# A change to a kernel

A Trainium2 kernel in raw Bass. Each change is traced through the code before it is run; then its result is given, and at the end why.

## The inputs

From the reference program:

~~~python
D_MODEL = 2048
BATCH = 1
SEQ = 256
DEPTH = 1
MEM_LEN = 256
MEM_HEADS = 4
MEM_HEAD_DIM = D_MODEL // MEM_HEADS
SC_W = D_MODEL // 4
SC_K = 3
RW_HEAD_DIM = 64
RW_W = D_MODEL // 4
RW_HEADS = RW_W // RW_HEAD_DIM
RW_LORA_W = 96
RW_LORA_A = 96
RW_LORA_G = 256
RW_DECAY_SCALE = math.exp(-0.5)
RW_LN_EPS = 64e-5
RET_HEADS = 4
RET_DK = 128
RET_DV = 2 * RET_DK
RET_CHUNK = 128
RET_LN_EPS = 1e-5
NSA_HEADS = 8
NSA_KV_HEADS = 2
NSA_DH = 64
NSA_GROUP = NSA_HEADS // NSA_KV_HEADS
CMP_LEN = 32
CMP_STRIDE = 16
CMP_HIDDEN = 256
SEL_BLOCK = 64
SEL_TOP = 16
WINDOW = 512
Q_BLOCK = 128
FFN_DIM = 5632
FFN_K = 3
ROPE_THETA = 10000.0
EPS = 1e-6
N_BRANCH = 4
SC_SIZES = (SC_W, SC_W, SC_W)
RW_SIZES = (RW_W, RW_W, RW_W, RW_LORA_W, RW_LORA_A, RW_LORA_G)
RET_SIZES = (RET_HEADS * RET_DK, RET_HEADS * RET_DK, RET_HEADS * RET_DV, RET_HEADS * RET_DV)
NSA_SIZES = (NSA_HEADS * NSA_DH,) + (NSA_KV_HEADS * NSA_DH,) * 6 + (NSA_HEADS * 3,)
GATE_SIZES = (D_MODEL,) * N_BRANCH
~~~

The reference program's inputs, by name, type and shape:

~~~text
x: float32 [1, 256, 2048]
mem: float32 [1, 256, 2048]
positions: int32 [1, 256]
ln_mix_pre: float32 [1, 2048]
ln_mix_post: float32 [1, 2048]
ln_mem_q: float32 [1, 2048]
ln_mem_kv: float32 [1, 2048]
ln_mem_post: float32 [1, 2048]
ln_ffn_pre: float32 [1, 2048]
ln_ffn_post: float32 [1, 2048]
w_in: float32 [1, 2048, 16088]
sc_conv: float32 [1, 3, 512]
rw_mu: float32 [1, 1984]
rw_w0: float32 [1, 512]
rw_w2: float32 [1, 96, 512]
rw_a0: float32 [1, 512]
rw_a2: float32 [1, 96, 512]
rw_g2: float32 [1, 256, 512]
rw_k_k: float32 [1, 512]
rw_k_a: float32 [1, 512]
rw_r_k: float32 [1, 8, 64]
rw_lnx_g: float32 [1, 512]
rw_lnx_b: float32 [1, 512]
nsa_cmp_pos: float32 [1, 2, 32, 64]
nsa_cmp_w1: float32 [1, 2, 2048, 256]
nsa_cmp_w2: float32 [1, 2, 256, 64]
w_branch: float32 [1, 2560, 2048]
w_out: float32 [1, 2048, 2048]
mem_wq: float32 [1, 2048, 2048]
mem_wkv: float32 [1, 2048, 4096]
mem_wo: float32 [1, 2048, 2048]
ffn_w_up: float32 [1, 2048, 11264]
ffn_conv_w: float32 [1, 3, 11264]
ffn_conv_b: float32 [1, 11264]
ffn_w_down: float32 [1, 5632, 2048]
~~~

## The kernel

This version passes the check below. Parts that the changes do not touch are left out, as marked.

~~~python
import math
from contextlib import ExitStack
import numpy as np
import concourse.bass as bass
from concourse import mybir
D = 2048
T = 256
P = 128
KT = D // P
MEM_HEADS, MEM_DH = 4, 512
RW_TILES, RW_CH = 4, 64
NCH = T // RW_CH
# ... lines 13 to 15 left out
NCMP = (T - 32) // 16 + 1
# ... lines 17 to 23 left out
def constant_columns():
    p = np.arange(P)
    i = np.arange(P)[None, :]
    cols = {}
# ... lines 28 to 31 left out
    cols["rot128"] = rot
    rot = np.zeros((P, P))
# ... lines 34 to 36 left out
    cols["rot64"] = rot
    cols["ones64"] = (p[:, None] // 64 == i // 64).astype(float)
    cols["ones128"] = np.ones((P, P))
    for g in range(2):
        cols[f"dup{g}"] = (p[:, None] == 64 * g + i % 64).astype(float)
    s, t = (p % 64)[:, None], np.arange(64)[None, :]
    cols["strict"] = (s < t).astype(float)
    cols["incl"] = (s <= t).astype(float)
    for n in range(6):
        b = 1 << n
# ... lines 47 to 52 stand in the diff
    cols["cmp_neg"] = np.where(seen, 0.0, NEG)
    cols["cmp_seen"] = seen.astype(float)
    cols["inv_ret"] = (1.0 / 10000.0 ** np.linspace(0.0, 1.0, 64))[p % 64][:, None]
    cols["inv_nsa"] = (10000.0 ** (-np.arange(0, 64, 2) / 64.0))[p % 32][:, None]
    return cols
def decay_table():
    d = np.arange(T)[None, :] - np.arange(P)[:, None]
    out = []
    for h in range(RET_HEADS):
        lg = math.log(1.0 - 2.0 ** (-5.0 - h))
        dec = np.where(d >= 0, np.exp(np.maximum(d, 0) * lg), 0.0) * 128 ** -0.5
        out += [dec, dec[:, :P]]
    return np.concatenate(out, 1).astype(np.float32)
def build_constants():
    cols = constant_columns()
    at, out = {}, 0
    for k, v in cols.items():
        at[k] = (out, v.shape[1])
        out += v.shape[1]
    return np.concatenate([v for v in cols.values()], 1).astype(np.float32), at
# ... lines 73 to 76 left out
VEC_AT = {}
for _n, _c in VEC:
    VEC_AT[_n] = (sum(c for _, c in VEC[:len(VEC_AT)]), _c)
NVEC = sum(c for _, c in VEC)
GROUPS, GROUP_CHUNKS = 4, 21
MIX = ([("rw", i) for i in (4, 5, 6, 7, 0, 1, 2, 3, 8, 9, 10, 11)] + [("zw", 0), ("za", 0), ("rw", 12), ("rw", 13)]
       + [("sc", i) for i in range(12)] + [("kv", i) for i in range(6)] + [("cmp", i) for i in range(4)]
       + [("q", i) for i in range(4)]
       + [("rq", i) for i in range(4)] + [("rk", i) for i in range(4)] + [("rv", i) for i in range(8)]
       + [("rg", i) for i in range(8)])
M_GATES = len(MIX)
for _g in range(GROUPS):
    MIX += [("gate", 16 * _g + i) for i in range(16)] + [("br", 5 * _g + i) for i in range(5)]
NMIX = len(MIX)
# ... lines 91 to 97 stand in the diff
          (14, 16, P, ("rw", 13)))
SCALED = [("shift", 0), ("shift", 1), ("shift", 2), ("shift", 3), ("shift", 4), ("sc", 0), ("sc", 1), ("sc", 2), ("sc", 3),
          ("kv", 0), ("kv", 1), ("q", 0), ("rq", 0), ("rk", 0), ("rg", 0), ("rg", 1)]
SCALED = {key: n + 1 for n, key in enumerate(SCALED)}
def split_at(m, h):
    return 2 * m + h + 1 if m >= 2 else 2 * h + m + 1
M_WOUT = NMIX
# ... lines 105 to 119 left out
def program(nc, A, const_dram, decay_dram, const_at, out):
    f32, i32 = mybir.dt.float32, mybir.dt.int32
    ALU, ACT, AX = mybir.AluOpType, mybir.ActivationFunctionType, mybir.AxisListType
    MUL, ADD, SUB, MAX, MIN = ALU.mult, ALU.add, ALU.subtract, ALU.max, ALU.min
    ctx = ExitStack()
    with ctx:
        def sb(name, shape, dt=f32):
            return ctx.enter_context(nc.sbuf_tensor(name, shape, dt))
        sems = {}
        def sem(name):
            if name not in sems:
                sems[name] = ctx.enter_context(nc.semaphore(name))
            return sems[name]
# ... lines 133 to 145 left out
        def partr(a, *dims):
            return part(a, *dims, dt=mybir.dt.float32r)
        raw = part(0, 2, 2, 8, P)
        wsplit = [partr(8192, 2, 8, P), partr(10240, 2, 8, P), partr(4096, 2, 8, P), partr(6144, 2, 8, P)]
        H = partr(12288, KT, 2 * T)
        trig = part(20480, 2, 2, T)
        cross = part(21504, 2, T)
        gsig = part(22016, T)
        arena = part(22272, 27600)
        def cc(name):
            a, n = const_at[name]
            return cst[:, a:a + n]
        def vv(name, i=0, n=1, rows=P):
            a, _ = VEC_AT[name]
            return vec[0:rows, a + i:a + i + n]
        def slab(a, n, t=None):
            ap = arena[:, a:a + n]
            return ap if t is None else ap.rearrange("p (i t) -> p i t", t=t)
        bank = ctx.enter_context(nc.psum_tensor("bank", [P, 2, 512], f32))
        big = bank[:, :, 0:T]
        sm = ctx.enter_context(nc.psum_tensor("sm", [P, 6, 512], f32))
        A0 = 22272
# ... lines 168 to 170 left out
        posf, posi = slab(23056, 256), part(A0 + 23312, T, dt=i32)
        zp = slab(0, 4112, 257)
        Z = slab(4112, 4096, T)
        sA = [slab(1024 * i, 1024) for i in range(4)]
        sB = [slab(8208 + 1024 * i, 1024) for i in range(4)]
        QR = slab(12304, 2048).rearrange("p (g two t) -> p g two t", two=2, t=64)
        sD = [slab(14352 + 1024 * i, 1024) for i in range(2)]
        sE = [slab(16400 + 1024 * i, 1024) for i in range(3)]
        scb = slab(19472, 1536).rearrange("p (b s t) -> p b s t", b=2, t=T)
        sct = slab(21008, 256)
        kvr = slab(21264, 1536, T)
        qn = slab(23056, 1024, T)
        kx = slab(24080, 2048).rearrange("p (b g h t) -> p b g h t", b=2, g=2, h=2)
        lora = slab(24080, 2048, 512)
        obr_sc = slab(26128, 1024, T)
        cw2k, cw2v = slab(27152, 256, P), slab(27408, 128, 64)
        vtok = slab(6160, 512).rearrange("p (b s c) -> p b s c", b=2, s=2)
# ... lines 188 to 194 stand in the diff
        sig, cs, dW = sA[0:3]
        aa = slab(21264, 1024)
        gl, kk, tmp, bonus = sB
        Bd, Cd = sD
        Zr, Zk, Zv, Zl = [slab(4112 + 1024 * i, 1024) for i in range(4)]
# ... lines 200 to 207 left out
        hidK = small[:, 80:140].rearrange("p (k c) -> p k c", k=2)
# ... lines 209 to 220 left out
        rv = slab(12304, 2048).rearrange("p (s c) -> p s c", s=2)
# ... lines 222 to 254 left out
        def y_done(quad, n):
            return (sem("half_used"), 2 * (M_DOWN + 11 * quad + 10) + 2) if n else (sem("y_mm"), quad + 1)
        block = ctx.enter_context(nc.Block())
        @block.sync
        def _(sp):
            def load_x(q):
                sp.dma_start(xT[:, 4 * q:4 * q + 4, :], A["xT"][:, 4 * q:4 * q + 4, :]).then_inc(sem(f"x_loaded{q}"), 16)
            hl, split = [sem(f"half_loaded{i}") for i in range(4)], sem("lo_done")
            def load(m, w, at):
                cols = w.shape[1]
# ... lines 265 to 299 left out
            for j in range(KT):
                load(M_WOUT + j, A["w_out"][j], one)
                if j == 1:
                    sp.wait_ge(sem("half_used"), 2 * (M_WOUT - 3) + 2)
                    sp.dma_start(memn, A["memT"]).then_inc(sem("mem_loaded"), 16)
                if j == 3:
                    sp.wait_ge(sem("half_used"), 2 * (M_WOUT - 3) + 2)
# ... lines 307 to 322 left out
        def _(pe):
            outd, half_used, lo_done = sem("chunk_out"), sem("half_used"), sem("lo_done")
            def columns_of(pair, s):
                return bank[:, s, :] if pair == 0 else sm[:, 2 * pair - 2 + s, :]
            def token_half(n, h, s, x, k0, dst, first, last):
                w = wsplit[(2 * n + h) % 4].rearrange("p l k c -> p l (k c)").rearrange("p l (k c) -> p l k c", c=4 * P)
                pe.wait_ge(lo_done, 2 * n + h + 1)
                for j in range(2):
                    k = k0 + 2 * h + j
                    xh, xl = x[:, k, s * P:(s + 1) * P], x[:, k, T + s * P:T + (s + 1) * P]
                    pe.matmul(dst, xh, w[:, 0, j, :], start=first and h == 0 and j == 0, stop=False,
                              skip_group_check=True)
                    pe.matmul(dst, xh, w[:, 1, j, :], start=False, stop=False, skip_group_check=True)
                    mm = pe.matmul(dst, xl, w[:, 0, j, :], start=False, stop=last and h == 1 and j == 1,
                                   skip_group_check=True)
                return mm
            def retention_values(n, step):
# ... lines 340 to 345 left out
                for h, s in order:
                    if c == 0 and h == 0:
                        pe.wait_ge(outd, first - 1 + 4 * quad + s)
                    mm = token_half(n, h, s, H, 4 * c, bank[:, s, :], c == 0, c == 3)
                    if s == 1:
                        mm.then_inc(half_used, 1)
                    elif c == 3 and h == 1:
                        mm.then_inc(sem("rv_first"), 1)
            def gate_half(n, h):
                g, i = divmod(MIX[n][1], 16)
                unit, c = divmod(i, 4)
                for s in range(2):
                    if c == 0 and h == 0:
                        if g == 0 and unit == 0:
                            pe.wait_ge(outd, M_GATES - 1 + s)
# ... lines 361 to 368 left out
                    mm = token_half(n, h, s, H, 4 * c, columns_of(unit, s), c == 0, c == 3)
                mm.then_inc(half_used, 1)
            def branch_half(n, h):
                g, b = divmod(MIX[n][1], 5)
# ... lines 373 to 379 left out
                mm.then_inc(half_used, 1)
            def merged_turned(g):
                pe.wait_ge(sem("merged"), g + 1)
                for k in range(4):
                    for s in range(2):
                        c = k % 2 * T + s * P
# ... lines 386 to 391 stand in the diff
                    retention_values(n, h)
                    return
                if what == "gate":
                    gate_half(n, h)
                    return
# ... lines 397 to 406 stand in the diff
                for term in ("high", "low") if h == 0 else ("low", "high"):
# ... lines 408 to 422 stand in the diff
                w = wsplit[2 * n + q // 2]
                for k in range(4 * q, 4 * q + 4):
                    pe.matmul(bank[:, n, :], w[:, 0, k % 8, :], H[:, k, :], start=k == 0, stop=False, skip_group_check=True)
            def first_low(n, h):
                pe.wait_ge(lo_done, split_at(n, h))
                for k in range(8 * h, 8 * h + 8):
                    mm = pe.matmul(bank[:, n, T:2 * T], wsplit[2 * n + h][:, 1, k % 8, :], H[:, k, 0:T], start=False,
                                   stop=h == 1 and k == 15, skip_group_check=True)
                return mm
            at_half = [4]
            def go(n, h=0):
                while at_half[0] < 2 * n + h:
                    mix_half(*divmod(at_half[0], 2))
                    at_half[0] += 1
            def sumsq(src, need, first, done, tiles=KT):
                for k in range(tiles):
# ... lines 439 to 564 left out
            def nsa_dup():
                pe.wait_ge(sem("scaled"), SCALED["kv", 0])
# ... lines 567 to 570 left out
                mm.then_inc(sem("nsa_dup_mm"), 1)
            def nsa_rot_k():
                pe.wait_ge(sem("scaled"), SCALED["kv", 1])
# ... lines 574 to 591 left out
            def nsa_cmp_out():
                pe.wait_ge(sem("nsa_hid"), 1)
# ... lines 594 to 604 left out
            def nsa_rot_kc():
                pe.wait_ge(sem("nsa_ready"), 2)
                pe.matmul(sm[:, 4, 64:94], cc("rot64"), kc0, start=True, stop=True).then_inc(sem("nsa_rope_mm"), 1)
# ... lines 608 to 647 left out
            def unit_pv(u):
# ... lines 649 to 656 left out
                for h in range(2):
# ... lines 658 to 660 left out
                    mm = pe.matmul(sm[r, 4 + q % 2, P:T], vtok[:, b, 1, 64 * g:64 * g + 64],
                                   pT[:, 512 + h * P:512 + (h + 1) * P], start=False, stop=False,
                                   skip_group_check=True)
                if b == 1:
                    mm = pe.matmul(sm[:, 4 + q % 2, 0:T], vcx[:, g, :], pcT[:, q, :], start=False, stop=True,
                                   skip_group_check=True)
# ... lines 667 to 695 left out
            for q in range(4):
# ... lines 697 to 699 left out
                if q == 1:
                    first_low(0, 0).then_inc(half_used, 1)
            first_low(0, 1).then_inc(half_used, 1)
            first_low(1, 0).then_inc(half_used, 1)
            first_low(1, 1).then_inc(half_used, 1)
# ... lines 705 to 769 left out
            rw_chunk_b(2)
            go(37, 1)
            rw_chunk_c(2)
            go(38)
# ... lines 774 to 779 stand in the diff
            nsa_cmp_out()
            go(40)
            rw_mean()
            go(40, 1)
# ... lines 784 to 825 left out
            def low_products(m, h, at, x, k0, n, dst, stop):
                pe.wait_ge(lo_done, at(2, 2 * m + h + 1))
# ... lines 828 to 832 left out
            def products(m, at, x0, k0, n0, x1, k1, n1, dst, start=True, stop=True, split=None):
# ... lines 834 to 836 left out
                low_products(m, 0, at, x0, k0, n0, dst, False).then_inc(half_used, 1)
# ... lines 838 to 840 left out
                high_products(m, 1, at, x1, k1, n1, dst, False, stop).then_inc(half_used, 1)
# ... lines 842 to 847 left out
            def quarter(m, q, x):
                w, o, b = wsplit[(2 * m + q // 2) % 4], q % 2 * 4, bank[:, m % 2, :]
                pe.wait_ge(lo_done, 2 * m + q // 2 + 1)
# ... lines 851 to 856 left out
            def two_chunks(m, x, ready, base, between):
                pe.wait_ge(prod_out, m - R_OFF - 1)
                pe.wait_ge(ready, base + 2)
                half(m, 0, x, start=True).then_inc(half_used, 1)
# ... lines 861 to 868 left out
                quarter(m, 3, x).then_inc(half_used, 1)
                quarter(m + 1, 3, x).then_inc(half_used, 2)
# ... lines 871 to 874 left out
            def y_norm(value):
                pe.wait_ge(sem("y_acc"), value)
                pe.matmul(sm[:, 5, 0:T], cc("ones128"), acc, start=True, stop=True).then_inc(sem("norm_mm"), 1)
# ... lines 878 to 890 left out
            def values_half(quad, c, h, s):
# ... lines 892 to 895 left out
                pe.wait_ge(lo_done, 2 * m + h + 1)
# ... lines 897 to 903 left out
                if s != V_FIRST:
                    mm.then_inc(half_used, 1)
# ... lines 906 to 958 left out
            pe.matmul(sm[:, 5, 0:T], cc("ones128"), sq[:, 1, :], start=False, stop=True).then_inc(sem("norm_mm"), 1)
            for q in range(4):
                pe.wait_ge(sem("stream_split"), 12 + q + 1)
                for c in range(2):
# ... lines 963 to 965 left out
                    if q % 2 == 0:
                        pe.wait_ge(lo_done, 2 * m + q // 2 + 1)
                    w = wsplit[(2 * m + q // 2) % 4]
                    for k in range(4 * q, 4 * q + 4):
                        pe.matmul(bank[:, m % 2, :], w[:, 0, k % 8, :], X1[:, k, :], start=k == 0, stop=False,
                                  skip_group_check=True)
# ... lines 972 to 974 left out
                    if q == 1 and c == 0:
                        mm.then_inc(half_used, 1)
                    elif q == 3:
                        mm.then_inc(half_used, 1 + c)
# ... lines 979 to 986 left out
            def down_half(quad, c, h, s):
# ... lines 988 to 999 left out
                pe.wait_ge(lo_done, 2 * m + h + 1)
# ... lines 1001 to 1006 left out
                if s != FIRST:
                    mm.then_inc(half_used, 1)
# ... lines 1009 to 1023 left out
        def _(act):
            outd = sem("chunk_out")
            act.sem_inc(sem("prod_out"), 2)
            act.dma_start(vec[:, :], A["vec"]).then_inc(sem("gains_loaded"), 16)
            cp, idt = ACT.Copy, ACT.Identity
# ... lines 1029 to 1035 left out
            half_loaded, half_used = [sem(f"half_loaded{i}") for i in range(4)], sem("half_used")
            one = lambda k, v: v
            def high(m, h, at, n=8):
                act.wait_ge(half_loaded[2 * (m % 2) + h], at(8, 16 * (m // 2 + 1)))
                if m >= 2:
                    act.wait_ge(half_used, at(2, 2 * m + h - 3))
                act.activation(wsplit[(2 * m + h) % 4][:, 0, 0:n, :], raw[:, m % 2, h, 0:n, :], cp)                    .then_inc(sem("hi_done"), 1)
            def x_high(q):
                act.wait_ge(sem(f"x_loaded{q}"), 16)
                for k in range(4 * q, 4 * q + 4):
                    act.activation(H[:, k, 0:T], xT[:, k, :], cp, scale=vv("ln_mix_pre", k)).then_inc(sem("hsplit_high"), 1)
# ... lines 1047 to 1053 left out
            x_high(3)
            for q in range(4):
                act.activation(sq0[:, 4 * q:4 * q + 4, :], xT[:, 4 * q:4 * q + 4, :], ACT.Square) \
                   .then_inc(sem("x_sq"), 1)
# ... lines 1058 to 1064 stand in the diff
                    g, unit = i // 16, i // 4 % 4
                    if g == 0 and unit == 3:
                        act.wait_ge(sem("obr_split"), 1)
                    elif unit == 0:
                        act.wait_ge(sem("merged"), g)
                    for s in range(2):
                        z = bank[:, s, :] if unit == 0 else sm[:, 2 * unit - 2 + s, :]
# ... lines 1072 to 1082 stand in the diff
                    k, z = divmod(at_half[0], 2)
                    at_half[0] += 1
                    if z == 0:
                        if k:
                            high(k + 1, 1, one)
                    else:
                        high(k + 2, 0, one)
                        mix_cross(k)
            def trig_sin():
                act.wait_ge(sem("trig_arg"), 1)
                act.activation(trig[:, :, :, :], trig[:, :, :, :], ACT.Sin).then_inc(sem("trig_ready"), 1)
            def rw_kk():
                act.wait_ge(sem("rw_mixed"), 1)
                for i in range(4):
                    mm = act.activation(s4(kk)[:, i, :], s4(Zk)[:, i, :], cp, scale=vv("rw_k_k", i))
# ... lines 1098 to 1125 left out
            def rw_gout():
                act.wait_ge(sem("rw_g_mm"), 1)
                act.activation(gl, sm[:, 0:2, :].rearrange("p b t -> p (b t)"), cp).then_inc(sem("rw_g_out"), 1)
            def wide(b, w=64):
                return sm[:, b:b + 2, :].rearrange("p b (g t) -> p (b g) t", t=w)
            def rw_v_out():
                act.wait_ge(sem("rw_s_mm"), 4)
                act.activation(g16(Vt), wide(2), cp).then_inc(sem("rw_v_out"), 1)
            def rw_c_out():
                act.wait_ge(sem("rw_s_mm"), 6)
                act.activation(g16(Ct), wide(2), cp).then_inc(sem("rw_s4_out"), 1)
# ... lines 1137 to 1139 left out
            def rw_rhs_out(c):
                act.wait_ge(sem("rw_rhs_mm"), c + 1)
                act.activation(q2(X0), quad(0, 0), cp).then_inc(sem("rw_rhs_out"), 1)
            def rw_y_out(c):
                act.wait_ge(sem("rw_y_mm"), c + 1)
                for b in range(2):
                    mm = act.activation(g16(Yc).rearrange("p (i c) t -> p i c t", c=4)[:, 2 * b:2 * b + 2, c, :],
                                        sm[:, b, 128:256].rearrange("p (j t) -> p j t", t=64), cp)
# ... lines 1148 to 1154 left out
            def nsa_kx():
                act.wait_ge(sem("zeroed"), 5)
                act.wait_ge(sem("nsa_dupk_mm"), 1)
                for h in range(2):
                    r = slice(64 * h, 64 * h + 64)
                    for b in range(2):
                        mm = act.activation(kx[r, b, :, h, :], sm[r, 4 + b, :].rearrange("p (g t) -> p g t", g=2), cp)
                mm.then_inc(sem("nsa_kx"), 1)
            def nsa_vt():
# ... lines 1164 to 1170 stand in the diff
                    mm = act.activation(vcx[r, :, 64 * h:64 * h + 64],
# ... lines 1172 to 1185 stand in the diff
            def nsa_pcT():
                act.wait_ge(sem("nsa_cmpT_mm"), 1)
                act.activation(pcT, sm[0:64, 4:6, :].rearrange("p b (q t) -> p (b q) t", t=T), cp) \
                   .then_inc(sem("nsa_pcT"), 1)
# ... lines 1190 to 1200 left out
            def unit_pT(u):
# ... lines 1202 to 1205 left out
                act.activation(pT[:, 512:768], sm[:, 3, 0:256], cp).then_inc(sem("nsa_pT"), 1)
                if u % 2 == 0 and u:
                    unit_o(u // 2 - 1)
            def unit_o(q):
                act.wait_ge(sem("nsa_pv_mm"), 2 * q + 2)
                act.activation(obr_nsa[:, q, :], sm[:, 4 + q % 2, 0:T], cp).then_inc(sem("nsa_o"), 1)
            def obr_high(src, n, x, name, need):
                act.wait_ge(sem(name), need)
                act.activation(X2[:, x:x + n, 0:T], src, cp).then_inc(sem("obr_high"), 1)
# ... lines 1215 to 1313 left out
            def cross_out(m, at, b):
                act.wait_ge(half_used, at(2, 2 * m + 2))
                act.activation(cross[:, b, :], bank[:, b, T:2 * T], cp).then_inc(sem("cross_out"), 1)
# ... lines 1317 to 1365 left out
            def turned(h):
                act.wait_ge(sem("ma_T_mm"), h + 1)
                act.activation(pmT[:, h % 2].rearrange("p s t -> p (s t)"), sm[:, 2, :], cp).then_inc(sem("ma_pT"), 1)
# ... lines 1369 to 1372 left out
            def values_out(quad, n):
# ... lines 1374 to 1376 left out
                else:
                    act.wait_ge(half_used, 2 * (M_MV + 4 * quad + 3) + 2)
# ... lines 1379 to 1402 left out
            def y_weighted(k):
                act.activation(yT[:, k, :], yT[:, k, :], cp, scale=vv("ln_mem_post", k)).then_inc(sem("y_weighted"), 1)
# ... lines 1405 to 1413 left out
            for q in range(4):
                act.wait_ge(sem("res_ready"), 4 + q + 1)
                for k in range(4 * q, 4 * q + 4):
                    act.activation(X1[:, k, 0:T], res[:, k, :], cp, scale=vv("ln_ffn_pre", k)).then_inc(sem("res_high"), 1)
                act.activation(msq[:, 4 * q:4 * q + 4, :], res[:, 4 * q:4 * q + 4, :], ACT.Square).then_inc(sem("res_sq"), 1)
            w2, b0 = VEC_AT["ffn_conv_w"][0] + 176, VEC_AT["ffn_conv_b"][0]
            def ffn_group(i, first, g, head):
                def inner_high(p):
                    act.wait_ge(sem("ffn_product"), i * PAIR_STEP + (2 * first + p + 1))
                    gt = slice(p, p + 1) if head else bass.ds(i * PAIR_STEP + p, 1)
                    act.activation(g[:, gt, 0:T], gtmp.unsqueeze(1), cp).then_inc(sem("g_high"), 1)
# ... lines 1425 to 1431 left out
                def gelu(p):
                    act.wait_ge(sem("ffn_tap"), at(2, 2 * (4 * first + 2 * p + 1)))
                    act.activation(ub[:, p % 2, 0, :], ub[:, p % 2, 0, :], ACT.Gelu_apprx_tanh).then_inc(sem("ffn_act"), 1)
# ... lines 1435 to 1474 left out
            def residual_scaled(n):
# ... lines 1476 to 1480 left out
                act.activation(x, x, cp, scale=root5c[:, s:s + 1]).then_inc(sem("res_T"), 1)
# ... lines 1482 to 1500 left out
        def _(pool):
# ... lines 1502 to 1508 left out
            pool.memset(kcx, 0.0).then_inc(sem("zeroed"), 1)
            pool.memset(zp[:, :, 0:1], 0.0).then_inc(sem("zeroed"), 1)
            pool.memset(seg, 1.0).then_inc(sem("zeroed"), 1)
            pool.wait_ge(sem("zeroed"), 3)
            pool.memset(g16(seg)[:, :, 0:1], 0.0).then_inc(sem("zeroed"), 1)
            def difference(m):
                a, b, rows, last = SHIFTS[m]
                pool.wait_ge(sem("scaled"), SCALED["shift", m])
                pool.tensor_tensor(Z[0:rows, a:b, :], zp[0:rows, a:b, 0:256], zp[0:rows, a:b, 1:257], SUB) \
# ... lines 1518 to 1525 left out
            link(pool.tensor_tensor(Bd, kk, aa, MUL))
            pool.wait_ge(sem("rw_exps"), 2)
            pool.tensor_tensor(Bd, Bd, cs, MUL)
            pool.wait_ge(sem("rw_cum"), 4)
# ... lines 1530 to 1535 stand in the diff
                pool.wait_ge(sem("scaled"), SCALED["sc", i])
                link(pool.tensor_tensor(c, c, x, MUL))
                link(pool.tensor_scalar(x, c, w[2], None, MUL))
                link(pool.tensor_scalar(t, c, w[1], None, MUL))
                link(pool.tensor_tensor(x[:, 1:], x[:, 1:], t[:, :T - 1], ADD))
                link(pool.tensor_scalar(t, c, w[0], None, MUL))
                link(pool.tensor_tensor(x[:, 2:], x[:, 2:], t[:, :T - 2], ADD))
                pool.tensor_tensor(obr_sc[:, i, :], x, b, MUL).then_inc(sem("sc_done"), 1)
# ... lines 1544 to 1549 stand in the diff
            pool.memset(vcx, 0.0).then_inc(sem("zeroed"), 1)
            pool.wait_ge(sem("nsa_hid"), 1)
            pool.tensor_copy(hidV[:, :, :, 1, :].rearrange("p k g c -> p (k g) c"),
                             hidV[:, :, :, 0, :].rearrange("p k g c -> p (k g) c")).then_inc(sem("nsa_hidV"), 1)
# ... lines 1554 to 1608 left out
        def _(dve):
# ... lines 1610 to 1621 left out
            def scaled_quarter(dst, src, q, name, done, n):
                for k in range(4 * q, 4 * q + 4):
                    mm = stt(dst[:, k, :], src[:, k, :], vv(name, k), rstd[:, :], MUL, MUL)
                mark(mm, done, n)
            one = lambda k, v: v
            def low(m, h, at, n=8):
                dve.wait_ge(sem("hi_done"), at(2, split_at(m, h)))
                w = wsplit[(2 * m + h) % 4]
                tt(w[:, 1, 0:n, :], raw[:, m % 2, h, 0:n, :], w[:, 0, 0:n, :].bitcast(f32), SUB).then_inc(sem("lo_done"), 1)
            def token_shift(m):
                a, b, rows, _ = SHIFTS[m]
                dve.wait_ge(sem("rw_diff"), m + 1)
                for i in range(a, b):
                    mm = stt(Z[0:rows, i, :], Z[0:rows, i, :], vv("rw_mu", i, rows=rows), zp[0:rows, i, 1:257], MUL, ADD)
# ... lines 1636 to 1642 stand in the diff
                        dve.wait_ge(sem("rw_y_mm"), NCH)
                    for s in range(2):
                        if s == 0:
                            dve.wait_ge(sem("rv_first"), i // 4 + 1)
                        else:
                            dve.wait_ge(sem("half_used"), 2 * n + 2)
                        ts(rv[:, s, i // 4 * 512:i // 4 * 512 + 512], bank[:, s, :], rcol[:, s:s + 1], None, MUL) \
                            .then_inc(sem("chunk_out"), 1 if s else 3)
                    return
                if what == "br":
                    branch_product(n)
                    return
                dve.wait_ge(sem("mix_cross"), CROSSED[n])
                rows, s, c = P, bank[:, n % 2, 0:T], cross[:, n % 2, :]
                if what == "rw":
                    d = zp[:, i if i < 12 else i + 2, 1:257]
                elif what == "zw":
                    d, rows = zp[:, 12, 1:257], 96
                elif what == "za":
                    d, rows = zp[:, 13, 1:257], 120
                elif what == "sc":
                    if i >= 6 and i % 3 == 0:
                        dve.wait_ge(sem("sc_done"), i // 3 - 1)
# ... lines 1666 to 1680 stand in the diff
                    d = rqk[:, i, :]
                elif what == "rk":
                    d = rqk[:, 4 + i, :]
                else:
# ... lines 1685 to 1687 left out
                tt(d[0:rows], s[0:rows], c[0:rows], ADD).then_inc(sem("chunk_out"), 1)
            def branch_product(n):
                g, b = divmod(MIX[n][1], 5)
                unit = BRANCH_OF[b]
                dve.wait_ge(sem("half_used"), 2 * n + 2)
                dve.wait_ge(sem("gate_out"), 8 * g + 2 * unit + 2)
                z = bank[:, :, :] if unit == 0 else sm[:, 2 * unit - 2:2 * unit, :]
# ... lines 1695 to 1698 left out
            def merged_low(g):
                dve.wait_ge(sem("stream_high"), g + 1)
                tt(X1[:, 4 * g:4 * g + 4, T:2 * T], sm[:, 4:6, :].rearrange("p b (k t) -> p (b k) t", t=T),
                   X1[:, 4 * g:4 * g + 4, 0:T].bitcast(f32), SUB).then_inc(sem("stream_split"), 1)
# ... lines 1703 to 1721 left out
            def scaled(key, last, x, n):
                dve.wait_ge(sem("chunk_out"), AT[last] + 1)
                tt(x, x, bc(rstd[0:x.shape[0], :], n), MUL).then_inc(sem("scaled"), 1)
            def scaled_shift(m):
                a, b, _, last = SHIFTS[m]
                if m == 3:
                    dve.wait_ge(sem("chunk_out"), AT[last] + 1)
# ... lines 1729 to 1809 left out
            dve.wait_ge(sem("zeroed"), 4)
# ... lines 1811 to 1869 left out
            def level2(n):
                dve.wait_ge(sem("rw_p2_mm"), 2 * n - 1)
                mm = tt(g16(Xm), g16(Xm), wide(2), SUB)
                if n < 5:
                    dve.wait_ge(sem("rw_p2_mm"), 2 * n)
                    mm = tt(g16(Zm), g16(Zm), wide(0), SUB)
                mark(mm, "rw_x_ready", n + 1)
            def nsa_blocks(kv):
                dve.wait_ge(sem("nsa_dup_mm"), 1)
                src = sm[:, 4 + kv, :].rearrange("p (g c l o) -> p g c l o", g=2, l=8, o=2)
                for o in range(2):
                    r = slice(64 * o, 64 * o + 64)
                    for hi in range(2):
                        for g in range(2):
                            pos = vv("cmp_pos", 16 * kv + 8 * hi, 8)[r]
                            mm = tt(blk[r, kv, 8 * hi:8 * hi + 8, g, :],
                                    src[r, g, hi:hi + NCMP, :, o].rearrange("p c l -> p l c"),
                                    bl(pos, NCMP), ADD)
# ... lines 1888 to 1895 stand in the diff
            q2 = lambda a: a.rearrange("p (b t) -> p b t", b=2)
            wc = WC.rearrange("p (i c) -> p i c", c=4)
            def state(c):
                dve.wait_ge(sem("rw_ds_mm"), c + 1)
# ... lines 1900 to 2123 left out
            def ma_low(h):
                s = slice(4 * h, 4 * h + 4)
                dve.wait_ge(sem("ma_o_high"), h + 1)
                tt(X2[:, s, T:2 * T], sm[:, 3:5, :].rearrange("p b (k t) -> p (b k) t", t=T),
                   X2[:, s, 0:T].bitcast(f32), SUB).then_inc(sem("ma_o"), 1)
            def add_cross(dst, number, b):
                dve.wait_ge(sem("cross_out"), number)
                tt(dst, bank[:, b:b + 1, 0:T], cross[:, b:b + 1, :], ADD).then_inc(sem("prod_out"), 1)
            def crossed(m):
                return m - R_OFF - 1 - (KT if m >= M_WQ else 0)
            def low_quarter(dst, src, q, need, first, done):
                s = slice(4 * q, 4 * q + 4)
                dve.wait_ge(sem(need), first + q)
                tt(dst[:, s, T:2 * T], src[:, s, :], dst[:, s, 0:T].bitcast(f32), SUB).then_inc(sem(done), 1)
# ... lines 2138 to 2286 left out
            def residual_turned(n):
                b, t = divmod(n, 4)
                dst = resT[32 * t:32 * t + 32].rearrange("p s (k b c) -> p b s k c", b=4, c=32)[:, b]
                src = res[32 * b:32 * b + 32].rearrange("p k (s t c) -> p t s k c", s=2, c=32)[:, t]
                dve.transpose(dst, src).then_inc(sem("res_turned"), 1)
# ... lines 2292 to 2329 left out
def tiles(w, m=P):
    k = w.shape[0] // P
    return w.reshape(k, P, w.shape[1] // m, m).transpose(2, 1, 0, 3).reshape(w.shape[1] // m, P, k * m)
# ... lines 2333 to 2337 left out
def layout(x):
# ... lines 2339 to 2342 left out
    a["xT"] = x["x"][0].T.reshape(KT, P, T).transpose(1, 0, 2)
    a["memT"] = x["mem"][0].T.reshape(KT, P, T).transpose(1, 0, 2)
    a["positions"] = x["positions"]
    a["w_rw"] = np.concatenate([tiles(w_in[:, RW:RW + 1536]), tiles(w_in[:, RW + 1728:RW + 1984])])
    za = np.concatenate([w_in[:, RW + 1632:RW + 1728], w_in[:, NSA + 1280:NSA + 1304], np.zeros((D, 8), np.float32)], 1)
    a["w_zwa"] = np.concatenate([tiles(w_in[:, RW + 1536:RW + 1664]), tiles(za)])
    sc = tiles(w_in[:, :1536])
    a["w_sc"] = sc.reshape(3, 4, P, -1).transpose(1, 0, 2, 3).reshape(12, P, -1)
    a["w_nq"] = tiles(w_in[:, NSA:NSA + 512])
    a["w_kv"] = tiles(w_in[:, NSA + 512:NSA + 1280])
    a["w_rq"] = tiles(w_in[:, RET:RET + 512])
    a["w_rk"] = tiles(w_in[:, RET + 512:RET + 1024])
    a["w_rv"] = wide(w_in[:, RET + 1024:RET + 2048])
    a["w_rg"] = tiles(w_in[:, RET + 2048:RET + 3072])
# ... lines 2357 to 2363 stand in the diff
    a["lora_g"] = x["rw_g2"][0].reshape(2, P, 512).transpose(1, 0, 2)
    a["w_out"], a["w_q"], a["w_o"] = [tiles(x[k][0]) for k in ("w_out", "mem_wq", "mem_wo")]
    a["w_mk"] = tiles(x["mem_wkv"][0][:, :D])
    a["w_mv"] = wide(x["mem_wkv"][0][:, D:])
    up = tiles(x["ffn_w_up"][0])
    a["w_up"] = up.reshape(2, FT, P, -1).transpose(1, 0, 2, 3).reshape(2 * FT, P, -1)
# ... lines 2370 to 2375 left out
    parts["rw_mu"] = columns(np.concatenate([mu[:1632], z(32), mu[1632:1728], z(32), mu[1728:]]))
    parts["cmp_pos"] = x["nsa_cmp_pos"][0].reshape(2, 16, P).transpose(2, 0, 1).reshape(P, 32)
    pair = lambda v: v.reshape(-1, 2, FT, P).transpose(3, 0, 2, 1).reshape(P, -1)
# ... lines 2379 to 2397 left out
~~~

## The check

Each version is built for the chip and then run in the instruction-level simulator with its race detector on. The run must end, and the outputs must be finite and agree with the reference within bounds. A version can fail by a data race, a semaphore race, a deadlock, NaN or inf, wrong values, a read of memory that it has not written, or a refusal by the build. The simulator fills memory that was never written with NaN and refuses most reads of bytes that still belong to an earlier tile. The race detector takes semaphore waits and drains, with what follows from them, as order. Queue order serves between TensorE's matmuls and transposes, except in the row-tile case below; on another engine it does not order a compute instruction's write after an earlier compute instruction's read, whatever the distance. It also counts as data races, when nothing orders them, two engines on one PSUM bank and 32-partition quadrant, reads included; two matmuls from different row tiles of one tiling mode into one bank and quadrant; and two Pool instructions in which different Q7 cores both read or both write the same 16 partitions, the cores being counted from each operand's start partition. A wait on an engine's compute instruction covers its earlier compute instructions. Most reads of SBUF or PSUM bytes last written under another tensor's name are refused, padding included.

## Change 1, to the kernel above

~~~diff
--- before.py
+++ after.py
@@ -47,6 +47,7 @@
         cols[f"up{n}"] = ((s // (2 * b) == t // (2 * b)) & (s // b % 2 == 0) & (t // b % 2 == 1)).astype(float)
     cols["low0"] = ((s // 2 == t // 2) & (s % 2 == 1) & (t % 2 == 0)).astype(float)
     cols["eye64"] = (s == t).astype(float)
+    cols["add30"] = ((p[:, None] % 30 == np.arange(30)[None, :]) & (p[:, None] < 60)).astype(float)
     cols["causal"] = np.where(i <= p[:, None], 0.0, NEG)
     c = np.arange(NCMP)[None, :]
     seen = np.concatenate([(16 * c + 31 <= 128 * k + p[:, None]) for k in range(2)], 1)
@@ -91,7 +92,7 @@
 AT = {}
 for _n, _c in enumerate(MIX):
     AT[_c] = _n
-CROSSED = [sum(what not in ("rv", "gate", "br") for what, _ in MIX[:n + 1]) for n in range(NMIX)]
+CROSSED = [sum(what not in ("rv", "gate", "br", "cmp") for what, _ in MIX[:n + 1]) for n in range(NMIX)]
 BRANCH_OF = (0, 1, 2, 2, 3)
 BRANCH_X = (8, 12, 0, 4, 16)
 SHIFTS = ((4, 8, P, ("rw", 7)), (0, 4, P, ("rw", 3)), (8, 12, P, ("rw", 11)), (12, 14, 96, ("za", 0)),
@@ -188,7 +189,10 @@
         hidV = slab(6672, 256).rearrange("p (k g h c) -> p k g h c", k=2, g=2, h=2)
         vcx = slab(6928, 256, P)[0:64]
         blk = slab(18448, 960).rearrange("p (k i g c) -> p k i g c", k=2, i=16, g=2)
-        blk2 = partr(A0 + 15376, 2, 3072)
+        blk2 = [partr(A0 + 19472, 1028), partr(A0 + 23040, 1028)]
+        blk_parts = [b[:, 0:960].rearrange("p (i l c) -> p i l c", i=16, l=2) for b in blk2]
+        blk_sum = blk.rearrange("p k i g c -> p k i (g c)")
+        hidY = [slab(20504, 512), slab(18448, 512)]
         decay = slab(16400, 1536, 384)
         s4 = lambda a: a.rearrange("p (i t) -> p i t", t=T)
         g16 = lambda a: a.rearrange("p (g t) -> p g t", t=64)
@@ -386,6 +390,28 @@
                         mm = pe.transpose(sm[:, 4 + k // 2, c:c + P], merged[:, s, (4 * g + k) * P:(4 * g + k + 1) * P],
                                           cc("ident"))
                 mm.then_inc(sem("merged_T"), 1)
+            def compressed(n, h):
+                kv, c = divmod(MIX[n][1], 2)
+                w = wsplit[(2 * n + h) % 4].rearrange("p l k c -> p l (k c)").rearrange("p l (k c) -> p l k c", c=2 * P)
+                if c == 0 and h == 0:
+                    pe.wait_ge(outd, AT["cmp", 0] - 1 + kv)
+                    pe.wait_ge(sem("zeroed"), 7)
+                    pe.wait_ge(sem("blk_low"), kv + 1)
+                pe.wait_ge(lo_done, 2 * n + h + 1)
+                for j in range(4):
+                    k = 8 * c + 4 * h + j
+                    mm = pe.matmul(bank[:, (AT["cmp", 0] + kv) % 2, :], blk2[kv][:, 60 * k:60 * k + P], w[:, :, j, :],
+                                   start=k == 0, stop=k == 15, skip_group_check=True)
+                mm.then_inc(half_used, 1)
+            def compressed_sums():
+                for kv in range(2):
+                    pe.wait_ge(outd, AT["cmp", 0] + 3 + kv)
+                    for t in range(2):
+                        for l in range(2):
+                            mm = pe.matmul(sm[:, 5, 256 + 60 * kv + 30 * t:286 + 60 * kv + 30 * t],
+                                           hidY[kv][:, 256 * l + P * t:256 * l + P * t + P], cc("add30"),
+                                           start=l == 0, stop=l == 1)
+                mm.then_inc(sem("nsa_dup_mm"), 1)
             def mix_half(n, h):
                 what = MIX[n][0]
                 if what == "rv":
@@ -397,10 +423,11 @@
                 if what == "br":
                     branch_half(n, h)
                     return
+                if what == "cmp":
+                    compressed(n, h)
+                    return
                 if h == 0 and n >= 2:
                     pe.wait_ge(outd, n - 1)
-                if h == 0 and what == "cmp":
-                    pe.wait_ge(sem("blk_low"), MIX[n][1] // 2 + 1)
                 b = bank[:, n % 2, :]
                 w = wsplit[(2 * n + h) % 4]
                 pe.wait_ge(sem("hi_done"), 2 * n + h + 1)
@@ -408,15 +435,12 @@
                     if term == "low":
                         pe.wait_ge(lo_done, 2 * n + h + 1)
                     for k in range(8):
-                        c = (MIX[n][1] // 2 * 16 + 8 * h + k) * 30
                         if term == "high":
-                            dst, x = (b[:, 0:60], blk2[:, :, c:c + 30]) if what == "cmp" else (b, H[:, 8 * h + k, :])
-                            mm = pe.matmul(dst, w[:, 0, k, :], x, start=h == 0 and k == 0, stop=h == 1 and k == 7,
+                            mm = pe.matmul(b, w[:, 0, k, :], H[:, 8 * h + k, :], start=h == 0 and k == 0,
+                                           stop=h == 1 and k == 7, skip_group_check=True)
+                        else:
+                            mm = pe.matmul(b[:, T:2 * T], w[:, 1, k, :], H[:, 8 * h + k, 0:T], start=False, stop=False,
                                            skip_group_check=True)
-                        else:
-                            dst, x = (b[:, 30:60], blk2[:, 0, c:c + 30]) if what == "cmp" \
-                                else (b[:, T:2 * T], H[:, 8 * h + k, 0:T])
-                            mm = pe.matmul(dst, w[:, 1, k, :], x, start=False, stop=False, skip_group_check=True)
                 mm.then_inc(half_used, 1)
             def first_high(n, q):
                 pe.wait_ge(sem("hi_done"), split_at(n, q // 2))
@@ -774,6 +798,7 @@
             rw_chunk_a(3)
             go(38, 1)
             rw_chunk_b(3)
+            compressed_sums()
             go(39)
             rw_chunk_c(3)
             go(39, 1)
@@ -1058,7 +1083,7 @@
             act.dma_start(cst[:, :], const_dram).then_inc(sem("consts_loaded"), 16)
             def mix_cross(n):
                 what, i = MIX[n]
-                if what in ("rv", "br") or what == "gate" and i % 4 < 3:
+                if what in ("rv", "br", "cmp") or what == "gate" and i % 4 < 3:
                     return
                 act.wait_ge(half_used, 2 * n + 2)
                 if what == "gate":
@@ -1072,11 +1097,7 @@
                         act.activation(gts[:, unit, s, :], z, ACT.Sigmoid, scale=rcol[:, s:s + 1]) \
                            .then_inc(sem("gate_out"), 1)
                     return
-                if what == "cmp":
-                    s, d = bank[:, n % 2, 30:60], cross[:, n % 2, 0:30]
-                else:
-                    s, d = bank[:, n % 2, T:2 * T], cross[:, n % 2, :]
-                act.activation(d, s, cp).then_inc(sem("mix_cross"), 1)
+                act.activation(cross[:, n % 2, :], bank[:, n % 2, T:2 * T], cp).then_inc(sem("mix_cross"), 1)
             at_half = [0]
             def go(n, h=0):
                 while at_half[0] < 2 * n + h:
@@ -1164,7 +1185,7 @@
                 act.wait_ge(sem("nsa_vtok_mm"), 1)
                 act.activation(vtok.rearrange("p b s c -> p (b s c)"), sm[:, 4, :], cp).then_inc(sem("nsa_vtok"), 1)
             def nsa_vcx():
-                act.wait_ge(sem("zeroed"), 7)
+                act.wait_ge(sem("zeroed"), 9)
                 act.wait_ge(sem("nsa_cmp_mm"), 2)
                 for h in range(2):
                     r = slice(32 * h, 32 * h + 32)
@@ -1172,14 +1193,18 @@
                                         sm[r, 5, 0:128].rearrange("p (g t) -> p g t", g=2), cp)
                 mm.then_inc(sem("nsa_vcx"), 1)
             def nsa_hid():
-                act.wait_ge(outd, AT[("cmp", 3)] + 1)
-                act.activation(hidK, hidK, ACT.Gelu_apprx_tanh)
-                v = hidV[:, :, :, 0, 0:NCMP]
-                act.activation(v, v, ACT.Gelu_apprx_tanh).then_inc(sem("nsa_hid"), 1)
+                act.wait_ge(sem("zeroed"), 9)
+                act.wait_ge(sem("nsa_dup_mm"), 2)
+                act.activation(hidK.rearrange("p k c -> p (k c)"), sm[:, 5, 256:316], ACT.Gelu_apprx_tanh)
+                for k in range(2):
+                    mm = act.activation(hidV[:, k, :, 0, 0:NCMP],
+                                        sm[:, 5, 316 + 30 * k:346 + 30 * k].rearrange("p (g c) -> p g c", g=2),
+                                        ACT.Gelu_apprx_tanh)
+                mm.then_inc(sem("nsa_hid"), 1)
             def blk_high(kv):
                 act.wait_ge(sem("nsa_blk"), kv + 1)
-                act.activation(blk2[:, 0, 480 * kv:480 * kv + 480], blk[:, kv].rearrange("p i g c -> p (i g c)"), cp) \
-                   .then_inc(sem("blk_high"), 1)
+                act.wait_ge(sem("sc_done"), 4)
+                act.activation(blk_parts[kv][:, :, 0, :], blk_sum[:, kv], cp).then_inc(sem("blk_high"), 1)
             def nsa_cmp_exp():
                 act.wait_ge(sem("nsa_cmp_arg"), 1)
                 act.activation(esc, esc, ACT.Exp, scale=NSA_SCALE).then_inc(sem("nsa_cmp_e"), 1)
@@ -1530,6 +1555,8 @@
             pool.tensor_tensor(Cd, Zk, cs, MUL).then_inc(sem("rw_bc"), 1)
             pool.wait_ge(sem("rw_g_mm"), 1)
             pool.memset(kx, 0.0).then_inc(sem("zeroed"), 1)
+            pool.wait_ge(sem("trig_arg"), 1)
+            pool.memset(blk2[1][:, 960:1028].bitcast(f32), 0.0).then_inc(sem("zeroed"), 1)
             def short_conv(i):
                 b, c, x, t = [scb[:, i % 2, s, :] for s in range(3)] + [sct]
                 w = [vv("sc_conv", 4 * j + i) for j in range(3)]
@@ -1544,6 +1571,7 @@
             for i in range(4):
                 short_conv(i)
             pool.wait_ge(sem("sc_done"), 4)
+            pool.memset(blk2[0][:, 960:1028].bitcast(f32), 0.0).then_inc(sem("zeroed"), 1)
             pool.sem_inc(sem("branches"), 1)
             pool.wait_ge(sem("rw_s_mm"), 4)
             pool.memset(slab(6672, 256), 0.0).then_inc(sem("zeroed"), 1)
@@ -1636,7 +1664,15 @@
                 mm.then_inc(sem("rw_mixed"), 1)
             def evict(n):
                 what, i = MIX[n]
-                if what == "gate" or what == "rv" and i % 4 < 3 or what == "br" and i % 5 == 2:
+                if what == "gate" or what == "rv" and i % 4 < 3 or what == "br" and i % 5 == 2 \
+                        or what == "cmp" and i % 2 == 0:
+                    return
+                if what == "cmp":
+                    kv = i // 2
+                    dve.wait_ge(sem("half_used"), 2 * n + 2)
+                    dve.wait_ge(sem("sc_done"), 4)
+                    dve.tensor_copy(hidY[kv], bank[:, (AT["cmp", 0] + kv) % 2, :])\
+                        .then_inc(sem("chunk_out"), 1 if kv else 3)
                     return
                 if what == "rv":
                     if i == 3:
@@ -1666,15 +1702,6 @@
                     d = scb[:, i // 3 % 2, i % 3, :]
                 elif what == "kv":
                     d = kvr[:, i, :]
-                elif what == "cmp":
-                    kv, ht = divmod(i, 2)
-                    if kv:
-                        dve.wait_ge(sem("zeroed"), 7)
-                    s, c = bank[:, n % 2, 0:30], cross[:, n % 2, 0:30]
-                    d = hidK[:, ht, :]
-                    if kv:
-                        s, c = [v.rearrange("p (g c) -> p g c", g=2) for v in (s, c)]
-                        d = hidV[:, ht, :, 0, 0:NCMP]
                 elif what == "q":
                     d = qn[:, i, :]
                 elif what == "rq":
@@ -1888,8 +1915,7 @@
                 mm.then_inc(sem("nsa_blk"), 1)
             def blk_low(kv):
                 dve.wait_ge(sem("blk_high"), kv + 1)
-                tt(blk2[:, 1, 480 * kv:480 * kv + 480], blk[:, kv].rearrange("p i g c -> p (i g c)"),
-                   blk2[:, 0, 480 * kv:480 * kv + 480].bitcast(f32), SUB).then_inc(sem("blk_low"), 1)
+                tt(blk_parts[kv][:, :, 1, :], blk_sum[:, kv], blk_parts[kv][:, :, 0, :].bitcast(f32), SUB).then_inc(sem("blk_low"), 1)
             def u_out(c):
                 dve.wait_ge(sem("rw_u_mm"), c + 1)
                 dve.tensor_copy(q2(U), sm[:, 2:4, 0:128]).then_inc(sem("rw_u_out"), 1)
@@ -2357,7 +2383,7 @@
     gates = np.stack([wide(w_in[:, GATE + j * D:GATE + (j + 1) * D]) for j in range(4)])
     a["w_gate"] = gates.reshape(4, 4, 4, P, 16 * P).transpose(1, 0, 2, 3, 4).reshape(64, P, 16 * P)
     a["w_br"] = wide(x["w_branch"][0])
-    a["w_cmp1"] = np.concatenate([tiles(x["nsa_cmp_w1"][0, k]) for k in range(2)])
+    a["w_cmp1"] = x["nsa_cmp_w1"][0].reshape(4, 8, P, 2 * P).transpose(0, 2, 1, 3).reshape(4, P, 16 * P)
     w2 = x["nsa_cmp_w2"][0].reshape(2, 2, P, 64).transpose(2, 0, 1, 3)
     a["w_cmp2"] = np.concatenate([np.concatenate([w2, w2], -1)[:, 0].reshape(P, 2 * P), w2[:, 1].reshape(P, P)], 1)
     a["lora_wa"] = np.stack([x["rw_w2"][0], x["rw_a2"][0]], 1)
~~~

### Trace

1. The hunks, in order.
- `add30`: new constant, 128×30, ones where p%30 equals the column and p<60.
- `CROSSED` no longer counts "cmp".
- `blk2` becomes two float32r buffers of 1028 columns at arena 19472 and 23040; `blk_parts`, `blk_sum`, `hidY` (arena 20504 and 18448, 512 each).
- PE: `compressed` writes `bank`, waits on `chunk_out`, `zeroed` 7, `blk_low`, `lo_done`; `compressed_sums` writes `sm[:,5,256:376]`, increments `nsa_dup_mm`.
- `mix_half` routes "cmp" to `compressed` and loses its cmp cases.
- `compressed_sums()` is called before `go(39)`.
- ACT: `mix_cross` skips cmp; `nsa_vcx` waits `zeroed` 9; `nsa_hid` reads PSUM; `blk_high` waits `sc_done` 4.
- Pool: two memsets of `blk2` tails, each incrementing `zeroed`.
- DVE: `evict` copies `bank` to `hidY`; the old cmp eviction goes; `blk_low` re-indexed.
- `w_cmp1` gets a new layout.

2. Indices. MIX holds 16 rw/zw/za entries, 12 sc (16..27), 6 kv (28..33), cmp at 34..37, q at 38..41. `AT["cmp",0]`=34, so kv=0 uses bank 0 (n=34,35), kv=1 bank 1 (n=36,37). k = 8c+4h+j covers 0..15. The stationary operand spans 60k..60k+128; k=15 ends at 1028, the buffer's size. The moving operand `w[:, :, j, :]` is 2×256 = 512 columns, one bank. Both operands are float32r. `w_cmp1` as (4,8,P,256) puts k-tiles 4h..4h+3 in half h, as in `token_half`. Output partitions 0..29 are high, 30..59 low; `add30` sums them, l=0,1 sums the weight parts. The arithmetic agrees.

3. `chunk_out`. Before cmp the count equals n+1 after evict(n). evict(35) adds 3 (34→37), evict(37) adds 1 (→38), the same total. `compressed` kv=0 waits 33: evict(32) has freed bank 0. kv=1 waits 34: evict(33) has freed bank 1. n=38 waits 37 (evict(35), bank 0), n=39 waits 38 (evict(37), bank 1). `compressed_sums` waits 37 and 38 for the `hidY` copies. ACT's `cross` reads of banks for n=32,33 precede those evictions through `mix_cross`. The banks are guarded.

4. Uninitialised bytes in `blk2`. Columns 0..960 come from `blk_high`/`blk_low`, 960..1028 from the memsets; `zeroed` 7 is waited before the first matmul. The tail of `blk2[0]` is arena 20432..20500, of `blk2[1]` 24000..24068, short of `kx` at 24080. All 128 partitions of `hidY` are copied from a fully written bank. No unwritten read.

5. Overlaps. `blk2[0]` (19472..20500) and `hidY[0]` (20504..21016) lie over `scb` and the first 8 columns of `sct`; `sc_done` 4 is waited by ACT, DVE and Pool. `blk2[1]` (23040..24068) covers `posf`, `posi` and `qn`; the memset waits `trig_arg`; `qn` is first written at evict(38), after `half_used` 78, so after the n=37 matmuls. `hidY[1]` (18448..18960) overwrites `blk` kv=0 and 32 columns of kv=1; evict(37) follows the kv=1 matmuls, which waited `blk_low` 2, itself after `blk_high` 2. These close.

6. `zeroed` increments, all on Pool: kcx 1, zp 2, seg 3, (wait 3) seg column 4, kx 5, `blk2[1]` tail 6, `blk2[0]` tail 7, hidV 8, vcx 9. Waiters: DVE 4, ACT `nsa_kx` 5, PE 7, ACT 9. The values 7 and 9 match the new count.

7. Can a wait be met by different increments? `nsa_kx` waits 5, and a sixth increment now follows `memset(kx)` with only `pool.wait_ge(sem("trig_arg"), 1)` between. Both come from one engine; the Trainium skill, "GPSIMD Engine Reference", states each Q7 core takes instructions in turn and completion needs all eight cores, and the check counts a wait on an engine's compute instruction as covering its earlier compute instructions. The passing code already has back-to-back increments 6,7 waited together, which alone decides nothing; the covering rule is what closes it. Wait 7 against increment 8 closes the same way.

8. Pool neighbours. The `blk2[0]` memset follows `pool.wait_ge(sem("sc_done"), 4)`, so the conv reads of `scb` are done. `pool.sem_inc(sem("branches"), 1)` follows it but signals `obr_sc`, covered by that wait. Both memsets span 128 partitions from 0, each core on its own 16. A float32 write into a float32r operand: the Trainium skill does not say whether the build accepts it; a small refusal risk stays.

9. `sm[:,5]`. `compressed_sums` writes columns 256..376 of bank 5 with no wait for earlier readers of that bank. Earlier readers: DVE `nsa_blocks(1)` reads `sm[:,5,:]`; it precedes `nsa_blk` 2 → `blk_high` → `blk_low` 2, waited by `compressed` kv=1, closed. ACT `nsa_kx` reads `sm[r, 4 + b, :]`, b=1 being bank 5, after `nsa_dupk_mm`, and increments `nsa_kx`. `compressed_sums` does not wait on `nsa_kx`. Order would come if ACT issues `nsa_kx` before an ACT instruction whose semaphore PE or DVE waits on earlier: `high` (through `hi_done`/`lo_done`, PE has waited up to the count 2·38+1 by `go(38,1)`) or `rw_rhs_out`. ACT's call order and the place of the dup-k matmul are left out. If the dup-k matmul comes after `compressed_sums`, it overwrites the whole bank while `nsa_hid` may read it, unless it lies after `nsa_cmp_out`'s wait on `nsa_hid`. In the passing code `nsa_cmp_out` writes `sm[:,5,0:128]` just before `go(40)`, so bank 5 was free there; `compressed_sums` is about three halves earlier.

10. Later users of bank 5. `nsa_cmp_out` waits `nsa_hid` 1, which covers the three Gelu reads. Between lie `go(39)`, `rw_chunk_c(3)`, `go(39,1)`; the printed rw chunk readers use banks 0..3. Each group in `compressed_sums` finishes (l=0,1) before the next `start`, so cleared bits do not harm.

11. `nsa_dup_mm`. First increment from `nsa_dup`, waited 1 by `nsa_blocks`; the second comes far later, causally after that wait (step 9 chain); `nsa_hid` waits 2. Unambiguous.

12. Deadlock. PE at n=34 needs `zeroed` 7, needing Pool's four convs, needing `scaled` sc 0..3 (chunks ≤27) and `rw_g_mm`, `rw_cum`, which Pool already passed for `sc_done`, waited by evict of sc chunks earlier. ACT `blk_high` waits `sc_done` 4, independent of later ACT work by the printed lines. `compressed_sums` needs evict(37) on DVE; PE now blocks on it before `rw_chunk_c(3)`, and n=39 directly after waits the same value 38 in the old code, so no new cycle. `nsa_hid` needs `zeroed` 9, after `rw_s_mm` 4, long past.

13. Removed waits. DVE's `zeroed` 7 for hidV is replaced by ACT's `zeroed` 9. Pool's copy of hidV waits `nsa_hid`. `CROSSED` and `mix_cross` drop cmp on both sides consistently.

14. Weighing. Counts, shapes and overlaps close on printed lines. The riskiest new access is the write into `sm[:,5,256:376]`; its printed earlier reader `nsa_blocks` is closed by `pe.wait_ge(sem("blk_low"), kv + 1)`, its reader by `nsa_dup_mm` 2, while the relation to `nsa_kx` lies in unseen lines. No printed line shows a fault; a pass is forecast, with a bank-5 race the chief alternative.

Verdict before the run: it passes the check (chance of passing: 62 in 100).

### Result

The version passed the check. It also gave the right result on a Trainium2 chip.

## Why change 1 passed

A near version read memory that it had not written, or went out of bounds:

~~~text
RuntimeError: Attempt to read data for sbuf tensor part12_60 (id: 22) accessed memory that's potentially conflicting with
  - part10_58 (line 144, 
~~~

From that version to this one:

~~~diff
--- before.py
+++ after.py
@@ -396,5 +396,5 @@
                 if c == 0 and h == 0:
                     pe.wait_ge(outd, AT["cmp", 0] - 1 + kv)
-                    pe.wait_ge(sem("zeroed"), 6)
+                    pe.wait_ge(sem("zeroed"), 7)
                     pe.wait_ge(sem("blk_low"), kv + 1)
                 pe.wait_ge(lo_done, 2 * n + h + 1)
@@ -1186,5 +1186,5 @@
                 act.activation(vtok.rearrange("p b s c -> p (b s c)"), sm[:, 4, :], cp).then_inc(sem("nsa_vtok"), 1)
             def nsa_vcx():
-                act.wait_ge(sem("zeroed"), 8)
+                act.wait_ge(sem("zeroed"), 9)
                 act.wait_ge(sem("nsa_cmp_mm"), 2)
                 for h in range(2):
@@ -1194,5 +1194,5 @@
                 mm.then_inc(sem("nsa_vcx"), 1)
             def nsa_hid():
-                act.wait_ge(sem("zeroed"), 8)
+                act.wait_ge(sem("zeroed"), 9)
                 act.wait_ge(sem("nsa_dup_mm"), 2)
                 act.activation(hidK.rearrange("p k c -> p (k c)"), sm[:, 5, 256:316], ACT.Gelu_apprx_tanh)
@@ -1557,5 +1557,5 @@
             pool.memset(kx, 0.0).then_inc(sem("zeroed"), 1)
             pool.wait_ge(sem("trig_arg"), 1)
-            pool.memset(slab(24000, 68), 0.0).then_inc(sem("zeroed"), 1)
+            pool.memset(blk2[1][:, 960:1028].bitcast(f32), 0.0).then_inc(sem("zeroed"), 1)
             def short_conv(i):
                 b, c, x, t = [scb[:, i % 2, s, :] for s in range(3)] + [sct]
@@ -1572,4 +1572,5 @@
                 short_conv(i)
             pool.wait_ge(sem("sc_done"), 4)
+            pool.memset(blk2[0][:, 960:1028].bitcast(f32), 0.0).then_inc(sem("zeroed"), 1)
             pool.sem_inc(sem("branches"), 1)
             pool.wait_ge(sem("rw_s_mm"), 4)
~~~

The weakest place is the stationary operand `blk2[kv][:, 60 * k:60 * k + P]`. `blk_high` and `blk_low` fill only columns 0..960, but k=14 reads 840..968 and k=15 reads 900..1028. The tail feeds only output partitions 60 and above, which `add30` multiplies by zero, yet it is still read. The deciding rule is the check's own, and the message applies it: most reads of SBUF or PSUM bytes last written under another tensor's name are refused, padding included.

The near version had no memset of `blk2[0][:, 960:1028]`. Those bytes, arena 20432..20500, were last written as `scb` under the arena's name. Counting the printed `part` calls, `part10_58` is likely `arena` and `part12_60` likely `blk2[0]`, so the refused read is likely the kv=0 matmul at k=14. The other tail was cleared through `slab(24000, 68)`: the right bytes under the arena's name, likely a second refusal (not run).

This version clears both tails through `blk2[...]` itself. They are the sixth and seventh `zeroed` increments, the `blk2[0]` one placed after `pool.wait_ge(sem("sc_done"), 4)`. `pe.wait_ge(sem("zeroed"), 7)` orders both before the first matmul. The near version on a chip: not run.

The trace in hindsight. Step 4 decided it, with step 6's count: both tails are memset and `zeroed` 7 is waited. It did not test the name the memsets write under.

Step 5, "covers `posf`, `posi` and `qn`": `blk2[1]` ends at 24068 and `qn` at 24080, so `qn`'s last 12 columns lie outside; the order argued there is unaffected.

Step 9, "about three halves earlier": two, halves (38,1) and (39,0).

Step 12, "n=39 directly after waits the same value 38": `go(39)` runs half (38,1); n=39's wait comes in `go(39, 1)`, after `rw_chunk_c(3)`. The new wait is therefore earlier, and that argument did not exclude a cycle. The step's list of what Pool's convs need also leaves out the new `pool.wait_ge(sem("trig_arg"), 1)` in front of them.

Steps 9, 10 and 12 rested on left-out lines. The result settles their doubts: no race reported on bank 5, no deadlock, and step 8's float32 memset builds.

To carry over. When a matmul operand is a 128-column window sliding over a buffer filled with a shorter stride, compute the last windows' end and check that the overhang is written through the same tensor name the matmul reads, with the wait count raised to cover that write.
